# A change to a kernel

A Trainium2 kernel in Tile. Each change is traced through the code before it is run; then its result is given, and at the end why.

## The inputs

From the reference program:

~~~python
D_MODEL = 2048
BATCH = 1
SEQ = 512
DEPTH = 1
HEAD_DIM = 64
MIX_WIDTH = D_MODEL
SWA_WIDTH = 3 * MIX_WIDTH // 8
SWA_HEADS = SWA_WIDTH // HEAD_DIM
SWA_KV_HEADS = SWA_HEADS // 3
SWA_GROUP = SWA_HEADS // SWA_KV_HEADS
WINDOW = 128
SWA_BLOCK = 128
REL_BUCKETS = 32
REL_MAX_DIST = 128
GLA_WIDTH = 3 * MIX_WIDTH // 8
GLA_HEADS = 4
GLA_DV = GLA_WIDTH // GLA_HEADS
GLA_DK = GLA_DV // 2
GLA_LOWRANK = 16
GLA_CHUNK = 64
GATE_NORMALIZER = 16.0
GATE_LOG_MIN = -1.0
SB_WIDTH = MIX_WIDTH - SWA_WIDTH - GLA_WIDTH
SB_HEADS = SB_WIDTH // HEAD_DIM
SB_BLOCK = 128
D_FF = 4 * D_MODEL
RMS_EPS = 1e-6
NEG_INF = -1e30
PROJ_SIZES = (
    SWA_WIDTH, SWA_KV_HEADS * HEAD_DIM, SWA_KV_HEADS * HEAD_DIM,
    GLA_HEADS * GLA_DK, GLA_HEADS * GLA_DK, GLA_WIDTH, GLA_WIDTH, GLA_LOWRANK,
    SB_WIDTH, SB_WIDTH, SB_WIDTH,
)
PROJ_WIDTH = sum(PROJ_SIZES)
kernel_name = 'hybrid_swa_gla_stickbreak_block'
_drawn_inputs = setup_inputs
def setup_inputs(seed: int = 0) -> dict:
    key = jax.random.key(seed)
    ks = jax.random.split(key, 15)
    f32 = jnp.float32
    def nrm(k, shape, scale):
        return jax.random.normal(k, shape, f32) * scale
    def gain(k, shape):
        return 1.0 + 0.05 * jax.random.normal(k, shape, f32)
    return {
        'x': nrm(ks[0], (BATCH, SEQ, D_MODEL), 1.0),
        'norm_mix': gain(ks[1], (DEPTH, D_MODEL)),
        'w_in': nrm(ks[2], (DEPTH, D_MODEL, PROJ_WIDTH), D_MODEL ** -0.5),
        'swa_sinks': nrm(ks[3], (DEPTH, SWA_HEADS), 0.5),
        'rel_bias': nrm(ks[4], (REL_BUCKETS, SWA_HEADS), 0.5),
        'gla_gate_w': nrm(ks[5], (DEPTH, GLA_LOWRANK, GLA_HEADS * GLA_DK), GLA_LOWRANK ** -0.5),
        'gla_gate_b': nrm(ks[6], (DEPTH, GLA_HEADS * GLA_DK), 0.1),
        'gla_norm': gain(ks[7], (DEPTH, GLA_DV)),
        'swa_out_norm': gain(ks[8], (DEPTH, SWA_WIDTH)),
        'sb_out_norm': gain(ks[9], (DEPTH, SB_WIDTH)),
        'w_out': nrm(ks[10], (DEPTH, MIX_WIDTH, D_MODEL), MIX_WIDTH ** -0.5),
        'norm_mlp': gain(ks[11], (DEPTH, D_MODEL)),
        'w_mlp_in': nrm(ks[12], (DEPTH, D_MODEL, D_FF), D_MODEL ** -0.5),
        'w_mlp_out': nrm(ks[13], (DEPTH, D_FF, D_MODEL), D_FF ** -0.5),
        'norm_final': gain(ks[14], (D_MODEL,)),
    }
def setup_inputs(seed=0):
    import zlib
    import numpy as np
    out = dict(_drawn_inputs(seed))
    spreads = {}
    factors = {'swa_sinks': 5.782,
     'gla_gate_b': 4.081,
     'gla_norm': 10.212,
     'sb_out_norm': 7.697,
     'swa_out_norm': 4.263,
     'norm_mlp': 2.99}
    for name, (base, spread) in spreads.items():
        noise = np.random.default_rng([zlib.crc32(name.encode()), seed]).standard_normal(out[name].shape)
        drawn = base * np.exp(spread * noise) if base else spread * noise
        out[name] = __import__('jax').numpy.asarray(drawn.astype(out[name].dtype))
    for name, factor in factors.items():
        out[name] = (out[name] * factor).astype(out[name].dtype)
    return out
~~~

## The kernel

This version passes the check below. Parts that the changes do not touch are left out, as marked.

~~~python
import math
from contextlib import ExitStack, nullcontext
import numpy as np
import concourse.bass as bass
import concourse.tile as tile
from concourse import mybir
from concourse._compat import with_exitstack
F32 = mybir.dt.float32
F32R = mybir.dt.float32r
BF16 = mybir.dt.bfloat16
I32 = mybir.dt.int32
AF = mybir.ActivationFunctionType
ALU = mybir.AluOpType
AX = mybir.AxisListType
P = 128
SEQ = 512
NT = SEQ // P
DM = 2048
DFF = 8192
HD = 64
SWA_H = 12
SWA_KV = 4
GLA_H = 4
DK = 96
DV = 192
LR = 16
SB_H = 8
EPS = 1e-6
NEG = -1e30
O_AQ, O_AK, O_AV = 0, 768, 1024
O_BQ, O_BK, O_BV, O_BR, O_LR = 1280, 1664, 2048, 2816, 3584
O_CQ, O_CK, O_CV = 3600, 4112, 4624
# ... lines 33 to 36 left out
    same = (i[:, None] // 64) == (i[None, :] // 64)
# ... lines 38 to 54 left out
def trunk(ctx, tc, x, norm_mix, w_in, sinks, rel_bias, gate_w, gate_b, gla_norm,
          swa_norm, sb_norm, w_out, norm_mlp, w1, w2, norm_final, hconst, honehot, out):
    nc = tc.nc
    V, S, G, T = nc.vector, nc.scalar, nc.gpsimd, nc.tensor
    S.preload_act_table_set("natural_log_exp_and_others")
    cst = ctx.enter_context(tc.tile_pool(name="cst", bufs=1))
    wp = ctx.enter_context(tc.tile_pool(name="wp", bufs=2))
    tp4 = ctx.enter_context(tc.tile_pool(name="tp4", bufs=4))
    sm = ctx.enter_context(tc.tile_pool(name="sm", bufs=4))
    dp = ctx.enter_context(tc.tile_pool(name="dp", bufs=1, space=bass.MemoryType.DRAM))
    pg = ctx.enter_context(tc.tile_pool(name="pg", bufs=4, space=bass.MemoryType.PSUM))
    pz = ctx.enter_context(tc.tile_pool(name="pz", bufs=4, space=bass.MemoryType.PSUM))
    def bcast(src, n, parts=P):
        return src.rearrange("(o n) -> o n", o=1).broadcast_to([parts, n])
    ident = cst.tile([P, P], F32, name="ident")
    nc.sync.dma_start(ident, hconst[:, 0:P])
    mhalf = cst.tile([P, 4], F32, name="mhalf")
    V.memset(mhalf, -0.5)
    def rsqrt_mean(ss, n, width):
        v = sm.tile([P, n], F32, tag=f"v{n}", name="v")
        V.tensor_scalar(out=v, in0=ss, scalar1=1.0 / width, scalar2=EPS, op0=ALU.mult, op1=ALU.add)
        r = sm.tile([P, n], F32, tag=f"r{n}", name="r")
        G.tensor_tensor(out=r, in0=v, in1=mhalf[:, :n], op=ALU.pow)
        return r
    def split_psum(ps_ap, hi_ap, lo_ap):
        S.activation(hi_ap, ps_ap, AF.Copy)
        V.tensor_tensor(out=lo_ap, in0=ps_ap, in1=hi_ap.bitcast(F32), op=ALU.subtract)
    def weights(segs, first=True, start=False):
        parts = []
        with tc.high_priority() if first else nullcontext():
            raw = wp.tile([P, 4, 512], F32, tag="raw", name="raw", bufs=2)
# ... lines 86 to 92 left out
            for half in range(2):
                part = raw[:, 2 * half : 2 * half + 2]
                hi = wp.tile([P, 2, 512], F32R, tag="whi", name="whi", bufs=3)
                lo = wp.tile([P, 2, 512], F32R, tag="wlo", name="wlo", bufs=3)
# ... lines 97 to 100 left out
    def products(ps, stat, mov, first, last):
        (sh, sl), (mh, ml) = stat, mov
        T.matmul(ps, lhsT=sh, rhs=mh, start=first, stop=False)
        T.matmul(ps, lhsT=sh, rhs=ml, start=False, stop=False)
        T.matmul(ps, lhsT=sl, rhs=mh, start=False, stop=last)
    def gemm_block(groups, acts, orient, evac, ahead=None):
        banks = []
        ng = len(groups)
        for gi, segs in enumerate(groups):
            wt = ahead(gi) if ahead else weights(segs)
            ah, al = acts[gi]
            for j in range(4):
                if gi == 0:
                    banks.append(pg.tile([P, 512], F32, tag="acc", name="acc"))
# ... lines 115 to 127 left out
    def bank(name):
        if nbank[0] < 0:
            if name != "Y":
                return pg.tile([P, 512], F32, tag="acc", name=name)
            nbank[0] = 4
        ring = [(pg, "acc")] * 4 + [(pz, "z")] * 4
        pool, tag = ring[nbank[0] % 8]
        nbank[0] += 1
        return pool.tile([P, 512], F32, tag=tag, name=name)
    def add(out_, a, b, eng=G):
        eng.tensor_tensor(out=out_, in0=a, in1=b, op=ALU.add)
    def sub(out_, a, b, eng=G):
        eng.tensor_tensor(out=out_, in0=a, in1=b, op=ALU.subtract)
    ORDER = ("A11", "S1", "S2", "A12", "S3", "S4", "A22")
    ORDER0 = ("A11", "A12", "S1", "S2", "S4", "S3", "A22")
    split = [None, None, None]
    def t_operands(quad, order, ahead=True, before=None):
        b11, b12, b21, b22 = ([quad(i, j, h) for h in range(2)] for i in (1, 2) for j in (1, 2))
        shape = [P, b11[0].shape[1], b11[0].shape[2]]
        def diff(o, a, b):
            for h in range(2):
                sub(o[h], a[h], b[h], V)
        src = {"A11": b11, "S1": b12, "S2": b12, "A12": b21, "S3": b11, "S4": b22, "A22": b21}
        for p in order:
# ... lines 152 to 154 left out
            with tc.high_priority() if ahead else nullcontext():
                res = []
                for half in src[p]:
                    hi = wp.tile(shape, F32R, tag="whi", name="whi", bufs=3)
                    lo = wp.tile(shape, F32R, tag="wlo", name="wlo", bufs=3)
# ... lines 160 to 175 left out
    def raw_tiles(srcs, more):
        res = []
        with tc.high_priority():
            for i, ap in enumerate(srcs):
                raw = (wp, more)[i // 2].tile([P, 4, 512], F32, tag="raw", name="raw", bufs=2)
                last_load[0] = nc.sync.dma_start(raw, ap.rearrange("(k p) n -> p k n", p=P)).ins
                res.append(raw)
        return res
    def strassen(quad, sops, mm, nb, after, order=ORDER, before=None, by_rows=False, ahead=True, beside=None, apart=False):
        X = Y = Z = None
        weights_ = t_operands(quad, order, ahead, before)
        step = next(weights_)
        while step:
# ... lines 189 to 192 left out
            if p == "A11":
                X = dst = [bank("X") for _ in range(nb)]
            elif p == "S1":
                Z = dst = [bank("Z") for _ in range(nb)]
            elif p == "A12" or apart and p == "A22":
                Y = dst = [bank("Y") for _ in range(nb)]
# ... lines 199 to 209 left out
    hp = ph1.enter_context(tc.tile_pool(name="hp", bufs=4, side="right"))
    pre = ExitStack()
    so = pre.enter_context(tc.tile_pool(name="so", bufs=1))
    px = ExitStack()
    xp = px.enter_context(tc.tile_pool(name="xp", bufs=1))
    def new_h(name):
        return (hp.tile([P, 4, 512], F32R, tag="hh", name=name + "h"),
                hp.tile([P, 4, 512], F32R, tag="hl", name=name + "l"))
    def t4k(name, shape):
        return tp4.tile(list(shape), F32, tag="t", name=name)
    def sa(name, shape=(P, 512), dt=F32):
        return ps.tile(list(shape), dt, tag="sa", name=name, bufs=6)
    def sb(name, shape=(P, 384), dt=F32):
        return p0.tile(list(shape), dt, tag="sb", name=name, bufs=6)
    def own(tag, bufs, name, shape=(P, 512), dt=F32):
        pool = ps if tag in ("raw2", "qkh", "v", "bias") else p0 if tag == "bqk" else pr if tag == "stage" else p1
        return pool.tile(list(shape), dt, tag=tag, name=name, bufs=bufs)
    def raw2(name):
        return own("raw2", 3, name)
    def qkh(name, shape=(P, 512), dt=F32):
        return own("qkh", 6, name, shape, dt)
    def stage(name):
        return own("stage", 3, name)
    def cv_stage(name):
        return so.tile([P, 512], F32, tag="cv", name=name, bufs=3)
    def values(name):
        return own("v", 2, name, (P, NT, HD))
    def junk():
        return tp4.tile([P, 512], BF16, tag="junk", name="junk", bufs=2)
    def kgroups(cols):
        return [[w_in[g * 512 : (g + 1) * 512, a:b] for a, b in cols] for g in range(4)]
    gT = cst.tile([P, 16], F32, name="gT")
    nc.sync.dma_start(gT, norm_mix)
    hT = [new_h(f"hT{q}") for q in range(4)]
    ssq = sm.tile([P, NT, 4], F32, tag="ssq", name="ssq")
# ... lines 245 to 247 left out
    for q in range(4):
        xs = [xp.tile([P, 512], F32, tag="xt", name="xt", bufs=16) for _ in range(NT)]
# ... lines 250 to 255 left out
        for a in range(4):
            tp = pz.tile([P, 512], F32, tag="z", name="tp")
# ... lines 258 to 265 left out
    ss4 = sm.tile([P, NT], F32, tag="ss4", name="ss4")
    V.reduce_sum(ss4, ssq, axis=AX.X)
    rt = cst.tile([P, NT], F32, name="rt")
    V.tensor_copy(rt, rsqrt_mean(ss4, NT, DM))
    R = cst.tile([P, SEQ], F32, name="R")
    ones = t4k("ones", (P, P))
    V.memset(ones, 1.0)
    def spread_rows():
        rp_ = pz.tile([P, 512], F32, tag="z", name="rps")
        for t in range(NT):
            diag = t4k("diag", (P, P))
            V.tensor_scalar_mul(diag, ident, rt[:, t : t + 1])
            T.matmul(rp_[:, t * P : (t + 1) * P], lhsT=ones, rhs=diag, start=True, stop=True)
        V.tensor_copy(R, rp_)
    dmix = {k: dp.tile([SEQ, w], F32, name=f"dmix{k}") for k, w in ((1536, 512), (0, 512), (512, 256), (768, 256), (1024, 512))}
    ev = [0]
    def scale_out(dst, src, scale):
        ev[0] += 1
        if ev[0] % 2 == 0:
            S.activation(dst, src, AF.Copy, scale=scale)
        else:
            V.tensor_scalar_mul(dst, src, scale)
    def copy_out(dst, src):
        ev[0] += 1
        if ev[0] % 2 == 0:
            S.copy(dst, src)
        else:
            V.tensor_copy(dst, src)
    def ev_rows(dst, stage=stage):
        def f(j, ps):
            tl = stage("rows")
            scale_out(tl, ps, rt[:, j : j + 1])
            nc.sync.dma_start(dst(j), tl)
        return f
    def ev_cols(dst):
        def f(j, ps):
            tl = stage("cols")
            V.tensor_tensor(out=tl, in0=ps, in1=R, op=ALU.mult)
            nc.sync.dma_start(dst[j], tl)
        return f
    def pipeline(items, stages, between=None):
        state = [dict() for _ in items]
        for step in range(len(items) + len(stages) - 1):
            if between and step in between:
                between[step]()
            for si in range(len(stages) - 1, -1, -1):
                k = step - si
                if 0 <= k < len(items):
                    with tc.high_priority() if si < 2 else nullcontext():
                        stages[si](state[k], *items[k])
    QS = HD ** -0.5
    dcv = dp.tile([SEQ, 512], F32, name="dcv")
    dcq, dck = ([dp.tile([P, SEQ], F32, name=f"{n}{j}") for j in range(4)] for n in ("dcq", "dck"))
    def cv_ahead(gi):
        return cv_weights[gi] if gi in cv_weights else weights(cv_groups[gi])
    def h_operands(g):
        sops = {}
# ... lines 323 to 325 left out
        def whole(name):
            t = tp4.tile([P, 4, 256], F32, tag="t", name=name)
            hi, lo, _ = sops[name]
            add(t, hi.bitcast(F32), lo.bitcast(F32), V)
            return t
        def parts(name, t):
            hi, lo = (so.tile([P, 4, 256], F32R, tag="s", name=n, bufs=8) for n in ("sh", "sl"))
            S.activation(hi, t, AF.Copy)
            V.tensor_tensor(out=lo, in0=t, in1=hi.bitcast(F32), op=ALU.subtract)
            sops[name] = hi, lo, None
# ... lines 336 to 348 left out
    bdram = dp.tile([SWA_H, P, 384], F32, name="bdram")
    def t5_bias():
        rb = so.tile([33, SWA_H], F32, name="rb")
        nc.sync.dma_start(rb[0:32], rel_bias)
        V.memset(rb[32:33], 1.0)
        oh = so.tile([33, 384], F32, name="oh")
        nc.sync.dma_start(oh, honehot)
        bps = pz.tile([P, 512], F32, tag="z", name="bps")
        T.matmul(bps[:SWA_H, :384], lhsT=rb, rhs=oh, start=True, stop=True)
        bv_sb = so.tile([SWA_H, 384], F32, name="bv_sb")
        V.tensor_copy(bv_sb, bps[:SWA_H, :384])
        nc.sync.dma_start(bdram, bv_sb.rearrange("h (o c) -> h o c", o=1).broadcast_to([SWA_H, P, 384]))
# ... lines 361 to 363 left out
    so2 = pre.enter_context(tc.tile_pool(name="so2", bufs=1, reuse_waits="tile"))
    hops.append(h_operands(1))
    cqk = [so2.tile([P, 4, 512], F32, name=f"cqk{n}") for n in range(2)]
    for g in range(2):
        sops = hops[g]
        raws = raw_tiles([w_in[k : k + 512, c : c + 512] for k in (g * 1024, g * 1024 + 512) for c in (O_CQ, O_CK)], so2)
        def quad(i, j, h):
            return raws[2 * (i - 1) + j - 1][:, 2 * h : 2 * h + 2]
        def mm(dst, s, wt, h, start, rows):
            (sh, sl, _), (wh, wl) = s, wt
            for u in rows:
                for j in range(2):
                    js = slice((2 * u + j) * P, (2 * u + j + 1) * P)
                    o = dst[u][:, j * 256 : (j + 1) * 256]
                    for k in range(2):
                        kc = 2 * h + k
                        T.matmul(o, lhsT=wh[:, k, js], rhs=sh[:, kc], start=start and j == 0 and k == 0, stop=False, skip_group_check=True)
                        T.matmul(o, lhsT=wh[:, k, js], rhs=sl[:, kc], start=False, stop=False, skip_group_check=True)
                        T.matmul(o, lhsT=wl[:, k, js], rhs=sh[:, kc], start=False, stop=h == 1 and k == 1, skip_group_check=True)
# ... lines 383 to 398 left out
        strassen(quad, sops, mm, 2, after, (ORDER0, ORDER)[g], by_rows=g == 1)
# ... lines 400 to 403 left out
    p0 = ph1.enter_context(tc.tile_pool(name="p0", bufs=1, reuse_waits="tile"))
    ps = ph1.enter_context(tc.tile_pool(name="ps", bufs=1, reuse_waits="tile"))
    pr = ph1.enter_context(tc.tile_pool(name="pr", bufs=1, reuse_waits="tile"))
    p1 = ph1.enter_context(tc.tile_pool(name="p1", bufs=1, reuse_waits="tile"))
    con = p1.tile([P, 2 * P + 2], F32, name="con")
# ... lines 409 to 414 left out
    identb = p0.tile([P, P], BF16, name="identb")
    negb = p0.tile([P, P], BF16, name="negb")
    V.tensor_copy(identb, ident)
    V.tensor_copy(negb, negf)
    sinkb = ps.tile([P, SWA_H], F32, name="sinkb")
    nc.sync.dma_start(sinkb, bcast(sinks, SWA_H))
    ggla = p1.tile([P, DV], F32, name="ggla")
    nc.sync.dma_start(ggla, bcast(gla_norm, DV))
    gw2 = p1.tile([33, 384], F32, name="gw2")
# ... lines 424 to 426 left out
    def twice(src):
        raw = raw2("raw2")
        for u in range(2):
            nc.sync.dma_start(raw[u * HD : (u + 1) * HD], src)
        return raw
    def split_q(raw):
        qh = qkh("qh", dt=F32R)
        S.activation(qh, raw, AF.Copy, scale=QS)
        hi = slice(HD, P)
        V.scalar_tensor_tensor(out=qh[hi], in0=raw[hi], scalar=QS, in1=qh[hi].bitcast(F32),
                               op0=ALU.mult, op1=ALU.subtract)
        return qh
    def split_k(raw):
        kh = qkh("kh", dt=F32R)
        kl = qkh("kl", dt=F32R)
        S.activation(kh, raw, AF.Copy)
        V.tensor_tensor(out=kl, in0=raw, in1=kh.bitcast(F32), op=ALU.subtract)
        return kh, kl
    def qk(z, qh, qs, k, ks, last=True):
        kh, kl = k
        T.matmul(z, lhsT=qh[:, qs], rhs=kh[:, ks], start=True, stop=False, skip_group_check=True)
        T.matmul(z, lhsT=qh[:, qs], rhs=kl[:, ks], start=False, stop=last, skip_group_check=True)
    hd, oC = {}, {}
    oc = [t4k("oc", (P, 2, 512)) for _ in range(2)]
    def sb_load(st, h, i):
        if i == 0:
            rows = slice(h % 2 * HD, h % 2 * HD + HD)
            v = values("cv")
            hd[h] = [twice(dcq[h // 2][rows]), twice(dck[h // 2][rows]), v]
            nc.sync.dma_start(v, dcv[:, h * HD : (h + 1) * HD].rearrange("(j p) d -> p j d", p=P))
    def sb_split(st, h, i):
        if i == 0:
            q, k, v = hd[h]
            hd[h] = split_q(q), split_k(k), v
    def sb_logits(st, h, i):
        n = (i + 1) * P
        m = max(n, 256)
        z = st["z"] = pz.tile([P, 512], F32, tag="z", name="z")
        qh, k, _ = hd[h]
        qk(z[:, :m], qh, slice(i * P, n), k, slice(0, m), False)
        T.matmul(z[:, i * P : n], lhsT=identb, rhs=negb, start=False, stop=True, skip_group_check=True)
        e = st["e"] = sa("e")
        S.activation(e[:, :n], z[:, :n], AF.Abs)
        S.activation(e[:, :n], e[:, :n], AF.Exp, scale=-1.0)
        S.activation(e[:, :n], e[:, :n], AF.Ln, bias=1.0)
    def sb_weights(st, h, i):
        n = (i + 1) * P
        z, e = st["z"], st["e"]
        V.scalar_tensor_tensor(out=e[:, :n], in0=z[:, :n], scalar=0.0, in1=e[:, :n], op0=ALU.max, op1=ALU.add)
        c = st["c"] = sa("c")
        rev = slice(n - 1, None, -1)
        V.tensor_tensor_scan(out=c[:, rev], data0=e[:, rev], data1=e[:, rev],
                             initial=0.0, op0=ALU.add, op1=ALU.bypass)
        V.tensor_tensor(out=c[:, :n], in0=z[:, :n], in1=c[:, :n], op=ALU.subtract)
        S.activation(c[:, :n], c[:, :n], AF.Exp)
    def sb_transpose(st, h, i):
        n = (i + 1) * P
        tp = pz.tile([P, 512], F32, tag="z", name="wtp")
        for j in range(i + 1):
            T.transpose(out=tp[:, j * P : (j + 1) * P], in_=st["c"][:, j * P : (j + 1) * P], identity=ident)
        wT = st["wT"] = sa("wT")
        copy_out(wT[:, :n], tp[:, :n])
    def sb_values(st, h, i):
        u = h % 2
        if i == 0 and u == 0:
            oC[h // 2] = pz.tile([P, 512], F32, tag="z", name="oC")
# ... lines 493 to 502 left out
    pipeline([(h, i) for h in range(SB_H) for i in range(NT)],
             [sb_load, sb_split, sb_logits, sb_weights, sb_transpose, sb_values], None)
    gsb = sa("gsb")
    nc.sync.dma_start(gsb, bcast(sb_norm, 512))
    ss = sm.tile([P, NT], F32, tag="ss4", name="ss4")
    for i in range(NT):
        S.activation(junk(), oc[i // 2][:, i % 2], AF.Square, accum_out=ss[:, i : i + 1])
    r = rsqrt_mean(ss, NT, 512)
    for i in range(NT):
        o = oc[i // 2][:, i % 2]
        V.scalar_tensor_tensor(out=o, in0=o, scalar=r[:, i : i + 1], in1=gsb, op0=ALU.mult, op1=ALU.mult)
        nc.sync.dma_start(dmix[1536][i * P : (i + 1) * P], o)
    dsil = [dp.tile([P, 768], F32, name=f"dsil{t}") for t in range(NT)]
    dav = dp.tile([SEQ, 256], F32, name="dav")
    def silu_rows(j, ps, c0):
        n = ps.shape[1]
        b, e = own("bqk", 3, "br", (P, 384))[:, :n], own("bv", 3, "sil", (P, 384))[:, :n]
        V.tensor_scalar_mul(b, ps, rt[:, j : j + 1])
        S.activation(e, b, AF.Abs)
        S.activation(e, e, AF.Exp, scale=-1.0)
        S.activation(e, e, AF.Ln, bias=1.0)
        V.scalar_tensor_tensor(out=e, in0=b, scalar=0.0, in1=e, op0=ALU.min, op1=ALU.subtract)
        S.activation(e, e, AF.Exp)
        V.tensor_tensor(out=e, in0=b, in1=e, op=ALU.mult)
        nc.sync.dma_start(dsil[j][:, c0 : c0 + n], e)
    def ev_avr(j, ps):
        a = own("avst", 1, "av", (P, 256))
        S.activation(a, ps[:, :256], AF.Copy, scale=rt[:, j : j + 1])
        nc.sync.dma_start(dav[j * P : (j + 1) * P], a)
        silu_rows(j, ps[:, 256:], 0)
    gemm_block(kgroups([(O_AV, O_AV + 256), (O_BR, O_BR + 256)]), hT, "A", ev_avr)
    def ev_br(j, ps):
        for u in range(2):
            silu_rows(j, ps[:, u * 256 : (u + 1) * 256], 256 + u * 256)
# ... lines 537 to 539 left out
    lsp = sa("lsp", (P, 16, 2 * LR), F32R)
    S.activation(lsp[:, :, 0:LR], lraw, AF.Copy)
    V.tensor_tensor(out=lsp[:, :, LR:], in0=lraw, in1=lsp[:, :, 0:LR].bitcast(F32), op=ALU.subtract)
    lps = pz.tile([P, 512], F32, tag="z", name="lps")
    for k in range(16):
# ... lines 545 to 547 left out
    blr = p0.tile([33, 512], F32, tag="blr", name="blr")
    V.memset(blr[32:33], 1.0)
    V.tensor_tensor(out=blr[0:32], in0=lps[0:32], in1=R[0:32], op=ALU.mult)
    dbc = [[dp.tile([P, 512], F32, name=f"dbc{i}{t}") for t in range(NT)] for i in range(3)]
    def b_block(i):
        gemm_block(kgroups([(O_BQ + i * 512, O_BQ + (i + 1) * 512)]), hT, "A", ev_rows(lambda j: dbc[i][j]))
    b_block(0)
    b_block(1)
    def b_rows(tag, name, t, c0):
        tl = own(tag, 3, name, (P, 384))
        a = 0
        while a < 384:
            i, c = divmod(c0 + a, 512)
            n = min(384 - a, 512 - c)
            nc.sync.dma_start(tl[:, a : a + n], dbc[i][t][:, c : c + n])
            a += n
        return tl
    trim = tri.bitcast(I32).rearrange("p (o q) -> p o q", o=1).broadcast_to([P, 4, P])
    gst = [None]
    def gl_load(st, t):
        st["bq"], st["bk"] = b_rows("bqk", "bq", t, 0), b_rows("bqk", "bk", t, 384)
    def gl_gates(st, t):
        ts = slice(t * P, (t + 1) * P)
        zp = pz.tile([P, 512], F32, tag="z", name="gate")
# ... lines 572 to 574 left out
        S.activation(g, g, AF.Exp, scale=-1.0)
        S.activation(g, g, AF.Ln, bias=1.0)
        V.scalar_tensor_tensor(out=g, in0=zp[:, :384], scalar=0.0, in1=g, op0=ALU.min, op1=ALU.subtract)
        V.tensor_scalar(out=g, in0=g, scalar1=1.0 / 16.0, scalar2=-1.0, op0=ALU.mult, op1=ALU.max)
        bp = pz.tile([P, 512], F32, tag="z", name="bcum")
# ... lines 580 to 583 left out
        V.scalar_tensor_tensor(out=qd, in0=st["bq"], scalar=DK ** -0.5, in1=qd, op0=ALU.mult, op1=ALU.mult)
        G.tensor_tensor(out=ki, in0=st["bk"], in1=ki, op=ALU.mult)
        lp = pz.tile([P, 512], F32, tag="z", name="blater")
# ... lines 587 to 590 left out
        dec = st["dec"] = sm.tile([P, 8], F32, tag="dec", name="dec")
        S.activation(dec[:DK], lp[:DK, 384:392], AF.Exp)
        G.tensor_tensor(out=ke, in0=st["bk"], in1=ke, op=ALU.mult)
    def gl_scores(st, t):
        if t:
            load_v(st, t)
        for nm in ("qd", "ki"):
            tp = pz.tile([P, 512], F32, tag="z", name="gtp")
# ... lines 599 to 602 left out
        sp = pz.tile([P, 512], F32, tag="z", name="sp")
# ... lines 604 to 609 left out
    def load_v(st, t):
        st["bv"] = b_rows("bv", "bva", t, 768), b_rows("bv", "bvb", t, 1152)
    def gl_values(st, t):
# ... lines 613 to 616 left out
        for c in range(2):
# ... lines 618 to 622 left out
            new = tp4.tile([DK, 768], F32, tag="t1", name="st", bufs=2)
            for pr, vt in enumerate(st["bv"]):
                dsp = pz.tile([P, 512], F32, tag="z", name="dsp")
# ... lines 626 to 629 left out
                for u in range(2):
# ... lines 631 to 633 left out
                    if state is None:
                        V.tensor_copy(new[:, hv], dsp[:DK, us])
                    else:
                        V.scalar_tensor_tensor(out=new[:, hv], in0=state[:, hv], scalar=dec[:DK, 2 * h + c : 2 * h + c + 1],
                                               in1=dsp[:DK, us], op0=ALU.mult, op1=ALU.add)
            gst[0] = new
        ssb = sm.tile([P, GLA_H], F32, tag="ssb", name="ssb")
        ob = []
        os = [pz.tile([P, 512], F32, tag="z", name="oB") for _ in range(2)]
        for pr, vt in enumerate(st["bv"]):
            for u in range(2):
                h = 2 * pr + u
                us = slice(u * DV, (u + 1) * DV)
                T.matmul(os[pr][:, us], lhsT=sc[:, h * P : (h + 1) * P], rhs=vt[:, us], start=(u == 0), stop=False,
                         skip_group_check=True)
        for pr, o in enumerate(os):
            for u in range(2):
                h = 2 * pr + u
                us = slice(u * DV, (u + 1) * DV)
                hv = slice(h * DV, (h + 1) * DV)
                for c in range(2):
                    if prev[c] is not None:
                        cs = slice(c * 64, c * 64 + 64)
                        T.matmul(o[cs, us], lhsT=qdT[:DK, h * P + c * 64 : h * P + c * 64 + 64], rhs=prev[c][:, hv],
                                 start=False, stop=(u == 1 and c == 1), skip_group_check=True)
        for pr, o in enumerate(os):
            for u in range(2):
                h = 2 * pr + u
                S.activation(junk()[:, :DV], o[:, u * DV : (u + 1) * DV], AF.Square, accum_out=ssb[:, h : h + 1])
            obp = own("ob", 3, "ob", (P, 384))
            V.tensor_copy(obp, o[:, :384])
            ob.append(obp)
        st["ob"], st["r"] = ob, rsqrt_mean(ssb, GLA_H, DV)
        st["sil"] = own("gsil", 1, "sil", (P, 768))
        nc.sync.dma_start(st["sil"], dsil[t])
    def gl_out(st, t):
        ts = slice(t * P, (t + 1) * P)
        for h in range(GLA_H):
            a = st["ob"][h // 2][:, h % 2 * DV : h % 2 * DV + DV]
            V.scalar_tensor_tensor(out=a, in0=a, scalar=st["r"][:, h : h + 1], in1=ggla, op0=ALU.mult, op1=ALU.mult)
        for pr in range(2):
            a = st["ob"][pr]
            G.tensor_tensor(out=a, in0=a, in1=st["sil"][:, pr * 384 : (pr + 1) * 384], op=ALU.mult)
        nc.sync.dma_start(dmix[768][ts], st["ob"][0][:, :256])
        nc.sync.dma_start(dmix[1024][ts, :128], st["ob"][0][:, 256:])
        nc.sync.dma_start(dmix[1024][ts, 128:], st["ob"][1])
    pipeline([(t,) for t in range(NT)], [gl_load, gl_gates, gl_scores, gl_values, gl_out],
             {3: lambda: b_block(2)})
    daqk = [[dp.tile([P, SEQ], F32, name=f"daqk{half}{j}") for j in range(4)] for half in range(2)]
    def aqk_block(half):
        gemm_block(kgroups([(O_AK + 128 * half, O_AK + 128 * half + 128), (O_AQ + 384 * half, O_AQ + 384 * half + 384)]),
                   hT, "W", ev_cols(daqk[half]))
# ... lines 686 to 701 left out
    def sw_split(st, h, ip):
        if ip:
            return
        g = h // 3
        if h % 3 == 0:
            kv[g][0] = split_k(kv[g][0])
        qb[h][0] = split_q(qb[h][0])
    def sw_logits(st, h, ip):
        if h % 2 == 0 and ip == 0:
            sw[h // 2] = [sm.tile([P, NT, 2], F32, tag=n, name=n, bufs=3) for n in ("mx", "nm", "den")]
        mx, nm, den = sw[h // 2]
        qh, bias = qb[h]
        z = pz.tile([P, 512], F32, tag="z", name="z")
        L = st["L"] = sa("L")
# ... lines 716 to 728 left out
    def sw_probs(st, h, ip):
        mx, nm, den = sw[h // 2]
        hu = slice(h % 2, h % 2 + 1)
        for u in range(2):
            i = 2 * ip + u
            us = slice(u * 256, u * 256 + (256 if i else P))
            S.activation(st["L"][:, us], st["L"][:, us], AF.Exp, bias=nm[:, i, hu], accum_out=den[:, i, hu])
    def sw_transpose(st, h, ip):
        tp = pz.tile([P, 512], F32, tag="z", name="ptp")
        pT = st["pT"] = sa("pT")
        for u in range(2):
            for j in range(2 if ip + u else 1):
                s = u * 256 + j * P
                T.transpose(out=tp[:, s : s + P], in_=st["L"][:, s : s + P], identity=ident)
        if ip:
            S.copy(pT, tp)
        else:
            S.copy(pT[:, :P], tp[:, :P])
            S.copy(pT[:, 256:], tp[:, 256:])
    def sw_values(st, h, ip):
        hu, hq = h % 2, h // 2
        if hu == 0 and ip == 0:
            oA[hq] = pz.tile([P, 512], F32, tag="z", name="oA")
        o = oA[hq]
        v = kv[h // 3][1]
        for u in range(2):
            i = 2 * ip + u
            c = i * P + hu * HD
            for j in range(2 if i else 1):
                s = u * 256 + j * P
                T.matmul(o[:, c : c + HD], lhsT=st["pT"][:, s : s + P], rhs=v[:, max(i - 1, 0) + j],
                         start=(hu == 0 and i == 0 and j == 0), stop=(hu == 1 and i == NT - 1 and j == 1),
                         skip_group_check=True)
        if hu == 0 or ip == 0:
            return
        mx, nm, den = sw[hq]
        es = sm.tile([P, NT, 2], F32, tag="es", name="es")
        pair = sinkb[:, h - 1 : h + 1].rearrange("p (o a) -> p o a", o=1).broadcast_to([P, NT, 2])
        V.tensor_tensor(out=es, in0=pair, in1=mx, op=ALU.subtract)
        S.activation(es, es, AF.Exp)
        V.tensor_tensor(out=es, in0=es, in1=den, op=ALU.add)
        V.reciprocal(es, es)
        for i in range(NT):
            V.tensor_tensor(out=oa[i][:, hq * P : (hq + 1) * P].rearrange("p (a d) -> p a d", a=2),
                            in0=o[:, i * P : (i + 1) * P].rearrange("p (a d) -> p a d", a=2),
                            in1=es[:, i].rearrange("p (a o) -> p a o", o=1).broadcast_to([P, 2, HD]), op=ALU.mult)
    pipeline([(h, ip) for h in range(SWA_H) for ip in range(2)],
             [sw_load, sw_split, sw_logits, sw_probs, sw_transpose, sw_values],
             {12: lambda: aqk_block(1)})
    gswa = tp4.tile([P, 768], F32, tag="t1", name="gswa", bufs=2)
    nc.sync.dma_start(gswa, bcast(swa_norm, 768))
    ss = sm.tile([P, NT, 2], F32, tag="ss8", name="ss8")
# ... lines 781 to 783 left out
    ssr = sm.tile([P, NT], F32, tag="ss4", name="ss4")
    V.reduce_sum(ssr, ss, axis=AX.X)
    rswa = rsqrt_mean(ssr, NT, 768)
    def norm_swa(np_, p):
        tiles = {(0, "A22"): (0, 1), (1, "S1"): (2, 3)}.get((np_, p), ())
        for i in tiles:
            for c in range(2):
                cs = slice(c * 384, (c + 1) * 384)
                o = oa[i][:, cs]
                V.scalar_tensor_tensor(out=o, in0=o, scalar=rswa[:, i : i + 1], in1=gswa[:, cs], op0=ALU.mult, op1=ALU.mult)
            nc.sync.dma_start(dmix[0][i * P : (i + 1) * P], oa[i][:, :512])
            nc.sync.dma_start(dmix[512][i * P : (i + 1) * P], oa[i][:, 512:])
    ph1.close()
    s1 = ctx.enter_context(tc.tile_pool(name="s1", bufs=16, side="right", reuse_waits="tile"))
    s3 = ctx.enter_context(tc.tile_pool(name="s3", bufs=4, side="right", reuse_waits="tile"))
    s4 = ctx.enter_context(tc.tile_pool(name="s4", bufs=1, side="right", reuse_waits="tile"))
    s2 = ctx.enter_context(tc.tile_pool(name="s2", bufs=9, side="right", reuse_waits="tile"))
    rp = ctx.enter_context(tc.tile_pool(name="rp", bufs=2, reuse_waits="tile"))
    def slot(pool, name, shape, dt=F32):
        return pool.tile(list(shape), dt, tag="s", name=name)
    merge = [None]
    nbank[0] = -1
    def row_group(acc, sops, wsrc, k1, k2, done=None, order=ORDER, rscale=None, before=None, beside=None, half=None,
                  last=False, start=None, loads=None):
        for np_ in range(2):
            raws = raw_tiles([wsrc[k : k + 512, n * 1024 + np_ * 512 : n * 1024 + np_ * 512 + 512]
# ... lines 810 to 812 left out
            def quad(i, j, h):
                return raws[2 * (i - 1) + j - 1][:, 2 * h : 2 * h + 2]
            def mm(dst, s, wt, h, start, rows):
                (sh, sl, _), (wh, wl) = s, wt
                for u in rows:
                    us = slice(u * P, (u + 1) * P)
                    for k in range(2):
                        kc = 2 * h + k
                        T.matmul(dst[u], lhsT=sh[:, kc, us], rhs=wh[:, k], start=start and k == 0, stop=False, skip_group_check=True)
                        T.matmul(dst[u], lhsT=sh[:, kc, us], rhs=wl[:, k], start=False, stop=False, skip_group_check=True)
                        T.matmul(dst[u], lhsT=sl[:, kc, us], rhs=wh[:, k], start=False, stop=h == 1 and k == 1, skip_group_check=True)
            def after(p, X, Y, Z, rows):
                todo = {"A11": [(X, 0, 0)], "S1": [(Z, 1, 1)], "S2": [(X, 0, 1)], "A12": [(Y, 0, 0)],
                        "S3": [(X, 1, 1)], "S4": [(Z, 0, 1)], "A22": [(X, 1, 0)]}[p]
                if last and np_ and p in ("S3", "A22"):
                    todo = todo + [(X, 1, 0)] if p == "S3" else [(Y, 1, 0)]
                for bk, th, nh in todo:
                    for u in rows:
                        a = acc[2 * th + u][nh][:, np_ * 512 : np_ * 512 + 512]
                        if start and p in ("A11", "S1", "S2", "A22"):
                            S.copy(a, bk[u])
                            nc.gpsimd.dma_start(a, start(2 * th + u, nh, np_), accum_op=ALU.add)
                        elif rscale:
                            merge[0] = V.scalar_tensor_tensor(out=a, in0=bk[u], scalar=rscale[2 * th + u], in1=a,
                                                              op0=ALU.mult, op1=ALU.add).ins
                        else:
                            merge[0] = V.tensor_tensor(out=a, in0=bk[u], in1=a, op=ALU.add).ins
                if done:
                    done(p, np_, rows)
                if half:
                    with tc.issue_after(split[1]):
                        half(np_, p)
            strassen(quad, sops, mm, 2, after, order, None if np_ else before, by_rows=done and np_, beside=beside, apart=bool(last and np_))
    places = [(s1, s1, True)] * 7 + [(s1, s2, True)] + [(s2, s2, True)] * 3
    def new_op():
        pool = places.pop(0)
        return slot(pool[0], "sh", (P, 4, 256), F32R), slot(pool[1], "sl", (P, 4, 256), F32R), pool
    def new_acc():
        acc_pool = {(0, 0): s4, (1, 0): s1, (2, 0): s2, (3, 0): s2}
        return [[slot(acc_pool.get((t, nh), s3), "acc", (P, 1024)) for nh in range(2)] for t in range(NT)]
    def will_free(*names_ops):
        places.extend(op[2] for op in names_ops)
    def split_bank(ps, hi, lo):
        S.activation(hi, ps, AF.Copy)
        V.tensor_tensor(out=lo, in0=ps, in1=hi.bitcast(F32), op=ALU.subtract)
    def nat_transpose(nat, op, u):
        ps = bank("tp")
        for k in range(4):
            T.transpose(out=ps[:, k * P : (k + 1) * P], in_=nat[:, k * P : (k + 1) * P], identity=ident)
        us = slice(u * P, (u + 1) * P)
        split_bank(ps.rearrange("p (k q) -> p k q", q=P), op[0][:, :, us], op[1][:, :, us])
    def s_operands(a, put, spare, eng, order=ORDER):
        def each(f, o, x, y):
            for u, tiles in enumerate(zip(o, x, y)):
                f(*tiles, eng[u % len(eng)])
        t = []
        for p in order:
            if p == "S1":
                each(sub, a[1, 1], a[1, 1], a[2, 1])
                each(add, a[2, 1], a[2, 1], a[2, 2])
            elif p == "S2":
                t.extend(spare())
                each(sub, t, a[2, 2], a[1, 1])
            elif p == "S4":
                each(sub, a[1, 2], a[1, 2], t)
            put(p, {"A11": a[1, 1], "S1": a[2, 1], "S2": t, "A12": a[1, 2], "S3": a[1, 1],
                    "S4": a[1, 2], "A22": a[2, 2]}[p])
            yield p
    QUADS = ((1, 1), (2, 1), (2, 2), (1, 2))
    def mixed_operands(k1, k2, tile_=lambda n: tp4.tile([P, 2, 512], F32, tag="t", name=n), spare=None, order=ORDER):
        a, sops = {}, {}
        for i, j in QUADS:
            n = tile_("nat")
            k0, c0 = (k1, k2)[j - 1], 0
            while c0 < 512:
                src = dmix[k0 + c0]
                w = src.shape[1]
                nc.sync.dma_start(n[:, :, c0 : c0 + w], src[(i - 1) * 256 : i * 256].rearrange("(u p) c -> p u c", p=P))
                c0 += w
            a[i, j] = [n]
        def put(name, tiles):
            op = sops[name] = new_op()
            for u in range(2):
                nat_transpose(tiles[0][:, u], op, u)
        steps = s_operands(a, put, lambda: [(spare or tile_)("spare")], (V,), order)
        def ready(p):
            assert next(steps) == p
            if p == order[-1]:
                will_free(*(sops[p] for p in ORDER))
        return sops, ready
    with tc.high_priority():
        sops, ready = mixed_operands(1536, 1024, lambda n: slot(s3, n, (P, 2, 512)), lambda n: slot(s1, n, (P, 2, 512)))
    def first_ops(p):
        for q in {"A11": ORDER[:1], "S1": ORDER[1:]}.get(p, ()):
            ready(q)
    def residual(t, nh, np_):
        c = nh * 1024 + np_ * 512
        return x[t * P : (t + 1) * P, c : c + 512]
    acc = new_acc()
    row_group(acc, sops, w_out, 1536, 1024, before=first_ops, half=norm_swa, start=residual)
    sops, ready = mixed_operands(0, 512, order=ORDER0)
    up_to = list(ORDER0)
    def next_ops(p):
        for _ in range(3 if p == ORDER0[0] else 1):
            if up_to:
                ready(up_to.pop(0))
    dx2 = [[dp.tile([P, 1024], F32, name=f"dx2{t}{nh}") for nh in range(2)] for t in range(NT)]
    gm = cst.tile([P, 16], F32, name="gm")
    nc.sync.dma_start(gm, norm_mlp)
    up_ops = {}
    xsq = [sm.tile([P, 4], F32, tag="ssq4", name="xsq") for _ in range(NT)]
    AT = {"A11": (0, 0), "A12": (0, 1), "A21": (1, 0), "A22": (1, 1)}
    part = {}
    def chunks(name, h):
        th, nh = AT[name]
        for k2 in range(0, 4, 2):
            ps = bank("tp")
            for k in range(2):
                c = h * 4 + k2 + k
                for u in range(2):
                    T.transpose(out=ps[:, k * 256 + u * P : k * 256 + (u + 1) * P],
                                in_=acc[2 * th + u][nh][:, c * P : (c + 1) * P], identity=ident)
            for k in range(2):
                c = nh * 8 + h * 4 + k2 + k
                yield k2 + k, ps[:, k * 256 : (k + 1) * 256], gm[:, c : c + 1]
    def up_op(name, h, pools):
        op = slot(pools[0], "sh", (P, 4, 256), F32R), slot(pools[1], "sl", (P, 4, 256), F32R), pools
        up_ops.setdefault(name, []).append(op)
        return op
    def sum_op(name, h, src, *pools):
        hi, lo, _ = up_op(name, h, pools)
        S.activation(hi, src, AF.Copy)
        V.tensor_tensor(out=lo, in0=src, in1=hi.bitcast(F32), op=ALU.subtract)
    def temp(name, h, pool):
        if pool is None:
            part[name, h] = tp4.tile([P, 4, 256], F32, tag="t", name=name)
        else:
            part[name, h] = slot(pool, name, (P, 4, 256))
        return part[name, h]
    def plain_op(name, h, pool, *pools):
        f = temp(name, h, pool)
        for k, ps, g in chunks(name, h):
            S.activation(f[:, k], ps, AF.Copy, scale=g)
        sum_op(name, h, f, *pools)
    def a21(h, pool, *pools):
        t1, t3 = part["A22", h], temp("S3", h, pool)
        for k, ps, g in chunks("A21", h):
            S.activation(t3[:, k], ps, AF.Copy, scale=g)
        add(t1, t1, t3, V)
        sum_op("S1", h, t1, *pools)
        sub(t3, t3, part["A11", h], V)
    def s2_op(h, *pools):
        t = part["A22", h]
        sub(t, t, part["A11", h], ENG[0][h])
        sum_op("S2", h, t, *pools)
    def s4_op(h, *pools):
        t = part["A12", h]
        sub(t, t, part["A22", h], ENG[1][h])
        sum_op("S4", h, t, *pools)
    def s3_op(h, *pools):
        t = part["S3", h]
        hi, lo, _ = up_op("S3", h, pools)
        S.activation(hi, t, AF.Copy, scale=-1.0)
        V.scalar_tensor_tensor(out=lo, in0=t, scalar=-1.0, in1=hi.bitcast(F32), op0=ALU.mult, op1=ALU.subtract)
    ENG = ((V, V), (V, V))
    STEPS = {
# ... lines 979 to 986 left out
    BEFORE = {
# ... lines 988 to 992 left out
    def row_rms2(sq, t):
        ss = sm.tile([P, 1], F32, tag="ss", name="ss")
        V.reduce_sum(ss, sq[t], axis=AX.X)
        v = cst.tile([P, 1], F32, name=f"r2{t}")
        V.tensor_scalar(out=v, in0=ss, scalar1=1.0 / DM, scalar2=EPS, op0=ALU.mult, op1=ALU.add)
        V.reciprocal(v, v)
        return v
    def row_scale(sq, t):
        ss = sm.tile([P, 1], F32, tag="ss", name="ss")
        V.reduce_sum(ss, sq[t], axis=AX.X)
        return rsqrt_mean(ss, 1, DM)
    FINAL = {"A12": (0, 0), "S3": (1, 1), "S4": (0, 1), "A22": (1, 0)}
    def squares(sq, t, nh, np_):
        junk = tp4.tile([P, 512], BF16, tag="junk", name="junk", bufs=2)
        S.activation(junk, acc[t][nh][:, np_ * 512 : np_ * 512 + 512], AF.Square,
                     accum_out=sq[t][:, 2 * np_ + nh : 2 * np_ + nh + 1])
    def x2_done(p, np_, rows):
        if (np_, p) in STEPS and rows[-1] == 1:
            STEPS[np_, p]()
        if p not in FINAL:
            return
        th, nh = FINAL[p]
        cs = slice(np_ * 512, np_ * 512 + 512)
        for u in rows:
            t = 2 * th + u
            nc.sync.dma_start(dx2[t][nh][:, cs], acc[t][nh][:, cs])
            squares(xsq, t, nh, np_)
    row_group(acc, sops, w_out, 0, 512, x2_done, ORDER0, before=next_ops)
    def up_operand(p):
        if p in BEFORE:
            BEFORE[p]()
    NG = DFF // 1024
    dS = [{p: [dp.tile([P, 4, 256], F32, name=f"dS{g}{p}{n}") for n in range(2)] for p in ORDER} for g in range(NG)]
    quads = {}
    def down_quads(b):
        g, j = divmod(b, 2)
        if j == 0:
            quads.clear()
        for i in (1, 2):
            if j == 0 or g == NG - 1:
                a = tp4.tile([P, 4, 256], F32, tag="t", name="av")
            else:
                a = slot((s1, s4)[i - 1], "av", (P, 4, 256))
            quads[i, j + 1] = a
    def down_split(g, p, t, last=False):
        hi = tp4.tile([P, 4, 256], F32R, tag="t1", name="dh", bufs=2)
        lo = t.bitcast(F32R) if last else tp4.tile([P, 4, 256], F32R, tag="t1", name="dl", bufs=2)
        S.activation(hi, t, AF.Copy)
        V.tensor_tensor(out=lo, in0=t, in1=hi.bitcast(F32), op=ALU.subtract)
        nc.sync.dma_start(dS[g][p][0], hi.bitcast(F32))
        nc.sync.dma_start(dS[g][p][1], lo.bitcast(F32))
    steps = {}
    def down_half(b, th):
        g, j = divmod(b, 2)
        q = dict(quads)
        def at(block, i, f):
            steps.setdefault((block, i), []).append(f)
        def s3():
            sub(q[1, 1], q[1, 1], q[2, 1], V)
            down_split(g, "S3", q[1, 1])
        def s12():
            add(q[2, 1], q[2, 1], q[2, 2], V)
            sub(q[1, 1], q[2, 2], q[1, 1], V)
        def s4():
            sub(q[1, 2], q[1, 2], q[1, 1], V)
            down_split(g, "S4", q[1, 2], True)
# ... lines 1059 to 1071 left out
    def steps_of(block):
        def beside(i):
            for f in steps.pop((block, i), ()):
                f()
        return beside
    for b in range(DFF // 512):
        raws = raw_tiles([w1[k * 512 : (k + 1) * 512, b * 512 : (b + 1) * 512] for k in range(4)], rp)
        def wquad(i, j, h):
            return raws[2 * (i - 1) + h][:, :, (j - 1) * 256 : j * 256]
        def mm(dst, s, wt, h, start, rows):
            (sh, sl, _), (wh, wl) = s[h], wt
            for j in range(2):
                js = slice(j * P, (j + 1) * P)
                o = dst[0][:, j * 256 : (j + 1) * 256]
                for k in range(4):
                    T.matmul(o, lhsT=wh[:, k, js], rhs=sh[:, k], start=start and j == 0 and k == 0, stop=False, skip_group_check=True)
                    T.matmul(o, lhsT=wh[:, k, js], rhs=sl[:, k], start=False, stop=False, skip_group_check=True)
                    T.matmul(o, lhsT=wl[:, k, js], rhs=sh[:, k], start=False, stop=h == 1 and k == 3, skip_group_check=True)
        down_quads(b)
        done = []
        def view(th, nh):
            return quads[th + 1, b % 2 + 1][:, 2 * nh : 2 * nh + 2]
        def finish(th, nh):
            v = view(th, nh)
            S.activation(v, v, AF.Square)
            if th in done:
                down_half(b, th)
            done.append(th)
# ... lines 1100 to 1114 left out
    fsq = [sm.tile([P, 4], F32, tag="ssq4", name="fsq") for _ in range(NT)]
# ... lines 1116 to 1154 left out
    def down_operands(g):
        sops = {}
        for p in ORDER:
            op = sops[p] = new_op()
            for n in range(2):
                nc.sync.dma_start(op[n].bitcast(F32), dS[g][p][n])
        will_free(*(sops[p] for p in ORDER))
        return sops
    def load_x2(np_):
        cs = slice(np_ * 512, np_ * 512 + 512)
        for th, nh in ((0, 0), (1, 1), (0, 1), (1, 0)):
            with tc.issue_after(last_load[0]) if np_ or th or nh else nullcontext():
                for t in (2 * th, 2 * th + 1):
                    nc.sync.dma_start(acc[t][nh][:, cs], dx2[t][nh][:, cs])
# ... lines 1169 to 1183 left out
_INS = ['x', 'norm_mix', 'w_in', 'swa_sinks', 'rel_bias', 'gla_gate_w', 'gla_gate_b', 'gla_norm',
        'swa_out_norm', 'sb_out_norm', 'w_out', 'norm_mlp', 'w_mlp_in', 'w_mlp_out', 'norm_final']
def kernel(**inputs):
# ... lines 1187 to 1190 left out
    def add(name, a):
        arrays[name] = a
        args.append(nc.dram_tensor(name, a.shape, mybir.dt.from_np(a.dtype), kind="ExternalInput").ap())
# ... lines 1194 to 1203 left out
    args.append(nc.dram_tensor("out", (SEQ, DM), F32, kind="ExternalOutput").ap())
# ... lines 1205 to 1209 left out
~~~

## The check

Each version is built for the chip and then run in the instruction-level simulator with its race detector on. The run must end, and the outputs must be finite and agree with the reference within bounds. A version can fail by a data race, a semaphore race, a deadlock, NaN or inf, wrong values, a read of memory that it has not written, or a refusal by the build. The simulator fills memory that was never written with NaN and refuses most reads of bytes that still belong to an earlier tile. Tile gives a tile its slot at its first write; tiles of one tag take their slots in the order in which the code first writes them, while other ready work may be reordered; a deadlock over slots is found when the kernel is built.

## Change 1, to the kernel above

~~~diff
--- before.py
+++ after.py
@@ -901,10 +901,12 @@
                 will_free(*(sops[p] for p in ORDER))
         return sops, ready
     with tc.high_priority():
-        sops, ready = mixed_operands(1536, 1024, lambda n: slot(s3, n, (P, 2, 512)), lambda n: slot(s1, n, (P, 2, 512)))
+        sops, first_ready = mixed_operands(1536, 1024, lambda n: slot(s3, n, (P, 2, 512)), lambda n: slot(s1, n, (P, 2, 512)))
+    first_up_to = list(ORDER)
     def first_ops(p):
-        for q in {"A11": ORDER[:1], "S1": ORDER[1:]}.get(p, ()):
-            ready(q)
+        for _ in range(2 if p == ORDER[0] else 1):
+            if first_up_to:
+                first_ready(first_up_to.pop(0))
     def residual(t, nh, np_):
         c = nh * 1024 + np_ * 512
         return x[t * P : (t + 1) * P, c : c + 512]
~~~

### Trace

1. The diff has one hunk with two parts.
 - The closure returned by the first `mixed_operands` is renamed from `ready` to `first_ready`. `with tc.high_priority()` now covers that call only, as it did before.
 - `first_ops` changes from "A11 at A11, the other six at S1" to a walk through `first_up_to`: two entries at A11, then one per call. It touches the `sh`/`sl` slots that `new_op` takes, the source tiles `a`, and the PSUM tiles that `nat_transpose` takes from `bank("tp")`.

2. Names and count. `first_ready` is bound before `row_group(... before=first_ops ...)` runs. The later rebinding of `ready` belongs to `next_ops` only. Calls by p give A11: A11, S1; S1: S2; S2: A12; A12: S3; S3: S4; S4: A22; A22: nothing. All seven are produced, each one call before its own p. `assert next(steps) == p` holds because the order is still ORDER. No `sops[p]` is looked up before it exists.

3. In-place sources. A11 is put before S1 does `each(sub, a[1, 1], a[1, 1], a[2, 1])`. A12 is put before S4 overwrites `a[1, 2]`. S3 reuses `a[1, 1]` after S2 has read it. The generator's sequence is unchanged, and Tile derives the dependencies from the accesses, so values stay right.

4. SBUF slots. `places.pop(0)` yields the same seven pairs in the same order, all `(s1, s1)`. The only other `new_op` calls come after this row group. `will_free` runs at A22, still inside the first row group's np_ = 0 pass. The `spare` tile in s1 is taken at S2, as before. This place closes.

5. PSUM tiles. Which pool do the transposes draw from? `nbank[0] = -1` is set before `row_group`. While it is negative, `if name != "Y": return pg.tile([P, 512], F32, tag="acc", name=name)` sends X, Z and every `tp` to pg tag "acc", which has `bufs=4`. Only `bank("Y")`, reached at A12 (`apart` is False for np_ = 0), sets the counter to 4 and opens the eight-bank ring, beginning with the pz slots. Each [P, 512] F32 tile is 2 KiB, a whole bank, as the Trainium skill gives the bank size.

6. Lifetimes. `X = dst = [bank("X") for _ in range(nb)]` with nb = 2 runs at A11. `after` reads X at A11, S2, S3 and A22, so both X tiles live until A22's product has been merged. `Z` is two tiles made at S1, and `after` reads them at S1 and at S4. X and Z together are 2 + 2 = 4, all of pg's slots, from S1 until S4.

7. The passing order. A11's two `tp` come at A11. The twelve `tp` for S1 through A22 are requested at `before("S1")`, ahead of Z. With X holding two slots, they rotate through the other two. Each is freed once `split_bank` has read it. Then Z takes those two. No `tp` is requested between Z and Y.

8. The new order by hand, assuming `before(p)` precedes p's own destination.
 - A11: four `tp`, then X (2 slots held).
 - S1: two `tp` for S2, then Z (4 held).
 - S2: `first_ready("A12")` requests two `tp` with `nbank[0]` still -1, so a fifth pg "acc" tile is wanted.
 It needs an X or Z slot. Z ends after S4's merge and X after A22's merge. Both products need operands whose transposes come later, after A12's `tp`. A12's `tp` therefore waits for a release that itself waits for A12's `tp`.

9. The lines of `strassen` and `t_operands` that call `before` are partly left out. Could one step of lookahead save it? If `before("S2")` ran ahead of Z, A12's `tp` would fit. Then `before("A12")` would ask for S3's `tp` after Z and before processing A12 calls `bank("Y")`. That is again a fifth pg tile, and S3 precedes both releases. The one-step shift moves the blocked tile from A12 to S3 without removing the cycle.

10. Could a reordering scheduler escape? Tiles of one tag are first written in code order, so Z cannot be put behind the later `tp`. High priority does not add a slot. `next_ops` uses a similar walk safely with regard to this path, because by then the counter is no longer negative and its banks come from the eight-bank ring.

11. Weighing. The renaming, operand order and SBUF slots hold. The PSUM demand exceeds pg's four slots between Z and Y, and neither X nor Z can be released before the blocked transposes. The forecast is a slot deadlock found at build, with the hidden position of the `before` call as the remaining uncertainty.

Verdict before the run: it deadlocks (chance of passing: 7 in 100).

### Result

The version deadlocked.

~~~text
DeadlockException: Deadlock detected!
Tile raw_5959 (needed by I-5960, InstDMACopy from kernel.py::181) is waiting for a slot of tag 'raw' (without tag= or offset=, a tile's tag is its name) of pool 'rp' (bufs=2); all of that tag's slots are held by raw_5566, raw_5568.
Tile tp_5700 (needed by I-5701, InstMatmult from kernel.py::861) is waiting for a slot of tag 'acc' of pool 'pg' (bufs=4); all of that tag's slots are held by X_5614, X_5615, Z_5672, Z_5673.
Tile acc_5561 (needed by I-5726, InstTensorCopy from kernel.py::833) is waiting for a slot of tag 's' of pool 's3' (bufs=4); all of that tag's slots are held by acc_5559, nat_5546, nat_5550, nat_5552.
Tile whi_5829 (needed by I-5831, InstActivation from kernel.py::160) is waiting for a slot of tag 'whi' (without tag= or offset=, a tile's tag is its name) of pool 'wp' (bufs=3); all of that tag's slots are held by whi_5768, whi_5772, whi_5825.
Tile raw_5957 (needed by I-5958, InstDMACopy from kernel.py::181) is waiting for a slot of tag 'raw' (without tag= or offset=, a tile's tag is its name) of pool 'wp' (bufs=2); all of that tag's slots are held by raw_5562, raw_5955.
If the tiles on a line above must be live at the same time, raise bufs= for their tag or give some of them another tag.
  line 1207, in kernel: with tile.TileContext(nc, schedule_with_timeline_sim=True) as tc:
~~~

## Trying a fix

Step 8 found it: tp_5700 is A12's fifth `acc` tile, behind X_5614, X_5615, Z_5672, Z_5673. The waits of acc_5561 and the weight tiles follow. First-group transposes need pz throughout, where Y leaves two slots, without advancing `nbank`, so the later ring keeps its order.

~~~diff
--- before.py
+++ after.py
@@ -856,6 +856,6 @@
         S.activation(hi, ps, AF.Copy)
         V.tensor_tensor(out=lo, in0=ps, in1=hi.bitcast(F32), op=ALU.subtract)
-    def nat_transpose(nat, op, u):
-        ps = bank("tp")
+    def nat_transpose(nat, op, u, take=bank):
+        ps = take("tp")
         for k in range(4):
             T.transpose(out=ps[:, k * P : (k + 1) * P], in_=nat[:, k * P : (k + 1) * P], identity=ident)
@@ -880,5 +880,5 @@
             yield p
     QUADS = ((1, 1), (2, 1), (2, 2), (1, 2))
-    def mixed_operands(k1, k2, tile_=lambda n: tp4.tile([P, 2, 512], F32, tag="t", name=n), spare=None, order=ORDER):
+    def mixed_operands(k1, k2, tile_=lambda n: tp4.tile([P, 2, 512], F32, tag="t", name=n), spare=None, order=ORDER, take=bank):
         a, sops = {}, {}
         for i, j in QUADS:
@@ -894,5 +894,5 @@
             op = sops[name] = new_op()
             for u in range(2):
-                nat_transpose(tiles[0][:, u], op, u)
+                nat_transpose(tiles[0][:, u], op, u, take)
         steps = s_operands(a, put, lambda: [(spare or tile_)("spare")], (V,), order)
         def ready(p):
@@ -902,5 +902,6 @@
         return sops, ready
     with tc.high_priority():
-        sops, first_ready = mixed_operands(1536, 1024, lambda n: slot(s3, n, (P, 2, 512)), lambda n: slot(s1, n, (P, 2, 512)))
+        sops, first_ready = mixed_operands(1536, 1024, lambda n: slot(s3, n, (P, 2, 512)), lambda n: slot(s1, n, (P, 2, 512)),
+                                           take=lambda n: pz.tile([P, 512], F32, tag="z", name=n))
     first_up_to = list(ORDER)
     def first_ops(p):
~~~

X and Z keep pg's four slots; Y and two transposes fit pz's four. The new order also makes acc_5561 and the next s3 accumulators wait for `nat` tiles. Those are freed by transposes that now need only pz, Y's product and s1 slots, so that wait should end. The s1 count stays 16: fourteen operands, one accumulator, one spare. The left-out position of `before` and scheduling over s3 remain the risk. Chance of passing: 80 in 100.

The patched version passed the check.

The pass confirms that a first-group `tp` waited in tag "acc"; it was not run on a chip. The patch cures the fault for the check and keeps the change's step-by-step puts. All these transposes, even those ahead of Z, now draw from pz; moving only those asked for after Z was not run. "A12's fifth `acc` tile" means the fifth live one, and A12 is a guess at left-out lines.

## Why change 1 failed

The deciding rule is that tiles of one tag are first written in code order and a full tag gives a slot only after a release; it comes from the check's text, with `bufs=4` and `bank` in the code. Before the change the last six operands were put at "S1", ahead of Z, so their `tp` rotated through the two slots that X left. The same order gave the `nat` tiles in s3 their last transposes before Z's first merge.

On a chip. The build stops while the instructions are being ordered, so no program exists and nothing reaches a chip.

The trace in hindsight. The forecast was right, by the right cause: step 8, with the lifetimes of step 6. Step 2 errs in "each one call before its own p": A11 is produced in its own call; the other six come one call early. Step 4 examined s1 and not s3, where accumulators now wait for `nat` tiles; the patched version passed with s3 unchanged, so that wait only followed from the blocked transposes, and step 11's "SBUF slots hold" stands. Steps 8 and 9 rested on the left-out place where `before` is called; the result settles that a `tp` is asked for after Z, but not which operand it serves.

To carry over. When operand preparation is spread over later steps, count the slots of each tag it shares with long-lived accumulators, and check that the release of its source tiles, for which accumulators may be queued in the same pool, does not itself depend on those accumulators.
